# A change to a kernel

A Trainium2 kernel in Tile. Each change is traced through the code before it is run; then its result is given, and at the end why.

## The inputs

From the reference program:

~~~python
D_MODEL = 1024
BATCH = 1
SEQ = 256
DEPTH = 2
GRID_W = 64
CTX_LEN = 256
HEAD_DIM = 64
A_HEADS = 6
A_KV_HEADS = 2
WINDOW = 128
B_HEADS = 4
NA_ROWS = 8
NA_COLS = 16
C_HEADS = 6
C_KV_HEADS = 2
MIX_WIDTH = (A_HEADS + B_HEADS + C_HEADS) * HEAD_DIM
Q_BLOCK = 128
ROPE_BASE = 10000.0
N_EXPERTS = 16
N_EXPERT_GROUPS = 4
TOP_K = 2
D_EXPERT = 512
EXPERT_BLOCK = 512
N_MOD = 6
LN_EPS = 1e-6
QK_EPS = 1e-6
NEG_INF = -1e30
DEEPNORM_ALPHA = (2 * DEPTH) ** 0.25
DEEPNORM_BETA = (8 * DEPTH) ** -0.25
PROJ_SIZES = (A_HEADS * HEAD_DIM, A_KV_HEADS * HEAD_DIM, A_KV_HEADS * HEAD_DIM,
              B_HEADS * HEAD_DIM, B_HEADS * HEAD_DIM, B_HEADS * HEAD_DIM,
              C_HEADS * HEAD_DIM, C_KV_HEADS * HEAD_DIM, C_KV_HEADS * HEAD_DIM)
PROJ_WIDTH = sum(PROJ_SIZES)
VALUE_SLOTS = (2, 5, 8)
kernel_name = 'hybrid_dit_parallel_heads_grouped_moe'
_drawn_inputs = setup_inputs
def setup_inputs(seed: int = 0) -> dict:
    key = jax.random.key(seed)
    ks = jax.random.split(key, 21)
    nrm = jax.random.normal
    f32 = jnp.float32
    col_scale = np.concatenate([np.full((s,), DEEPNORM_BETA if i in VALUE_SLOTS else 1.0, np.float32)
                                for i, s in enumerate(PROJ_SIZES)])
    return {
        'x': nrm(ks[0], (BATCH, SEQ, D_MODEL), f32),
        'c': nrm(ks[1], (BATCH, D_MODEL), f32),
        'ctx': nrm(ks[2], (BATCH, CTX_LEN, D_MODEL), f32),
        'c_ctx': nrm(ks[3], (D_MODEL,), f32),
        'w_in': nrm(ks[4], (DEPTH, D_MODEL, PROJ_WIDTH), f32) * (D_MODEL ** -0.5) * jnp.asarray(col_scale),
        'w_out': nrm(ks[5], (DEPTH, MIX_WIDTH, D_MODEL), f32) * (MIX_WIDTH ** -0.5 * DEEPNORM_BETA),
        'sink': 0.5 * nrm(ks[6], (DEPTH, A_HEADS), f32),
        'rpb': 0.1 * nrm(ks[7], (DEPTH, B_HEADS, 2 * NA_ROWS - 1, 2 * NA_COLS - 1), f32),
        'q_gain': 1.0 + 0.05 * nrm(ks[8], (DEPTH, HEAD_DIM), f32),
        'k_gain': 1.0 + 0.05 * nrm(ks[9], (DEPTH, HEAD_DIM), f32),
        'w_ada': nrm(ks[10], (DEPTH, D_MODEL, N_MOD * D_MODEL), f32) * (0.1 * D_MODEL ** -0.5),
        'b_ada': 0.01 * nrm(ks[11], (DEPTH, N_MOD * D_MODEL), f32),
        'ln1_g': 1.0 + 0.05 * nrm(ks[12], (DEPTH, D_MODEL), f32),
        'ln1_b': 0.01 * nrm(ks[13], (DEPTH, D_MODEL), f32),
        'ln2_g': 1.0 + 0.05 * nrm(ks[14], (DEPTH, D_MODEL), f32),
        'ln2_b': 0.01 * nrm(ks[15], (DEPTH, D_MODEL), f32),
        'w_router': nrm(ks[16], (D_MODEL, N_EXPERTS), f32) * (D_MODEL ** -0.5),
        'router_bias': 0.01 * nrm(ks[17], (N_EXPERTS,), f32),
        'w1': nrm(ks[18], (DEPTH, N_EXPERTS, D_MODEL, D_EXPERT), f32) * (D_MODEL ** -0.5),
        'w3': nrm(ks[19], (DEPTH, N_EXPERTS, D_MODEL, D_EXPERT), f32) * (D_MODEL ** -0.5),
        'w2': nrm(ks[20], (DEPTH, N_EXPERTS, D_EXPERT, D_MODEL), f32) * (D_EXPERT ** -0.5 * DEEPNORM_BETA),
    }
def setup_inputs(seed=0):
    import zlib
    import numpy as np
    out = dict(_drawn_inputs(seed))
    spreads = {}
    factors = {'sink': 38.277, 'rpb': 22.873, 'q_gain': 8.0, 'k_gain': 5.395}
    for name, (base, spread) in spreads.items():
        noise = np.random.default_rng([zlib.crc32(name.encode()), seed]).standard_normal(out[name].shape)
        drawn = base * np.exp(spread * noise) if base else spread * noise
        out[name] = jnp.asarray(drawn.astype(out[name].dtype))
    for name, factor in factors.items():
        out[name] = (out[name] * factor).astype(out[name].dtype)
    return out
~~~

## The kernel

This version passes the check below. Parts that the changes do not touch are left out, as marked.

~~~python
from contextlib import ExitStack
import numpy as np
import concourse.bass as bass
import concourse.tile as tile
from concourse import mybir
from concourse._compat import with_exitstack
F32 = mybir.dt.float32
F32R = mybir.dt.float32r
BF16 = mybir.dt.bfloat16
I32 = mybir.dt.int32
U32 = mybir.dt.uint32
AF = mybir.ActivationFunctionType
ALU = mybir.AluOpType
AX = mybir.AxisListType
PSUM = bass.MemoryType.PSUM
DRAM = bass.MemoryType.DRAM
P = 128
D = 1024
KT = 8
L = 2
NT_LAT = 2
GRID_W = 64
N_TOK = 512
HD = 64
NE = 16
DE = 512
CAP = (96, 60)
ALPHA = float((2 * L) ** 0.25)
EPS = 1e-6
NEG = -1e30
RPB_W = 127
BIG_TOK = 16384.0
RING_A = 3
ADA_EARLY = 2
# ... lines 35 to 40 stand in the diff
MOE_G = (20,)
WARM = (0, 20, 5, 4, 12, 0)
A_ORDER = (0, 3, 1, 4, 2, 5)
CONSTS = {}
_off = 0
for _n, _w in (("ident", 128), ("bmask", 64), ("sel", 2), ("cosx", 128), ("sinx", 128), ("iota", 128),               ("ig", 4), ("ie", 16), ("aux", 5), ("tri", 128), ("maskA", 256), ("ones", 128), ("big", 8)):
    if _n == "tri":
        N_KEEP = _off
    CONSTS[_n] = (_off, _w)
    _off += _w
N_CONST = _off
def const_blob():
# ... lines 53 to 60 left out
    m1 = np.where(i[None, :] >= i[:, None], 0.0, NEG)
    put("maskA", np.concatenate([m0, m1], 1))
# ... lines 63 to 73 left out
    c[0, CONSTS["big"][0]] = BIG_TOK
    put("aux", np.concatenate([i[:, None], np.broadcast_to(P * np.arange(4) - BIG_TOK, (P, 4))], 1))
# ... lines 76 to 80 left out
def layers(ctx: ExitStack, tc: tile.TileContext, x_in, x_ctx, c_in, w_in, w_out, w_ada, rows_in, lnv, sink, gains, rpbp,
           w_router, rbias, w1, w3, w2, consts, ln2c, bcol_in, out, dbg=None):
    nc = tc.nc
    V, S, G, T = nc.vector, nc.scalar, nc.gpsimd, nc.tensor
    def dump(name, ap):
        if dbg is not None and name in dbg:
            nc.sync.dma_start(dbg[name], ap)
    cpool = ctx.enter_context(tc.tile_pool(name="const", bufs=1))
    xpool = ctx.enter_context(tc.tile_pool(name="xs", bufs=1))
    ring = ctx.enter_context(tc.tile_pool(name="ring", bufs=RING_A))
    ringu = ctx.enter_context(tc.tile_pool(name="ringu", bufs=RING_U))
    wsp = ctx.enter_context(tc.tile_pool(name="wsp", bufs=3))
    sm = ctx.enter_context(tc.tile_pool(name="sm", bufs=6))
    dpool = ctx.enter_context(tc.tile_pool(name="dram", bufs=1, space=DRAM))
    cst = cpool.tile([P, N_KEEP], F32, name="cst")
    cT = cpool.tile([P, KT, 2], F32, name="cT")
    S.dma_start(cT, c_in)
    xs = xpool.tile([P, 4, D], F32, name="xs")
# ... lines 99 to 107 left out
    c2 = ringu.tile([P, 2048], F32, tag="wu", name="c2")[:, :N_CONST - N_KEEP]
    S.dma_start(c2, consts[:, N_KEEP:])
# ... lines 110 to 116 left out
    trib, onesb, big = cb("tri"), cb("ones"), cb("big")
# ... lines 118 to 121 left out
    G.tensor_scalar(out=nsink, in0=sinkb, scalar1=-1.0, scalar2=None, op0=ALU.mult)
# ... lines 123 to 136 left out
    S.activation(out=csil[:, :, 0:2], in_=cT, func=AF.Silu)
# ... lines 138 to 141 left out
    keep = {}
    def unit(src, pool=ring, tag="w"):
        t = pool.tile([P, 2048], F32, tag=tag, name="w")
        keep["unit"] = nc.sync.dma_start(t, src)
        return t
    def order(a, b, kind):
        tc.add_manual_dep(a.ins, b.ins.name, mybir.DependencyInfo(kind, mybir.DependencyReason.DATA), reason="order")
    zb = zeros.bitcast(BF16)
    def warm(n, bank, after=None):
        for _ in range(n):
            m = T.matmul(bank[:, 256:512], zb[:, :P], zb, start=True, stop=True)
            if after is not None:
                order(m, after, mybir.DependencyClass.NoSync)
            keep["warm"] = m
    def split_w(w, n=1024, eng=V, pair=None):
# ... lines 157 to 159 left out
        c = S.copy(h, w)
        d = eng.tensor_tensor(out=lo, in0=w, in1=h.bitcast(F32), op=ALU.subtract)
        if "head" in keep:
            first = keep["head"]
            order(c, first.pop(0) if len(first) > 1 else first[0], mybir.DependencyClass.NoSync)
        if "index" in keep and eng is V:
            order(d, keep["index"], mybir.DependencyClass.NoSync)
        return h, lo
    def mm3(out_, ah, al, bh, bl, start, stop):
        T.matmul(out_, ah, bh, start=start, stop=False)
        T.matmul(out_, ah, bl, start=False, stop=False)
        keep["product"] = T.matmul(out_, al, bh, start=False, stop=stop)
    def rsqrt(v, n):
        yi = sm.tile([P, n], I32, tag="rs_i", bufs=2, name="yi")
        V.tensor_scalar(out=yi, in0=v.bitcast(I32), scalar1=1, scalar2=None, op0=ALU.logical_shift_right)
        y = sm.tile([P, n], F32, tag="rs_y", bufs=2, name="y")
        V.tensor_scalar(out=y.bitcast(I32), in0=yi, scalar1=-1.0, scalar2=float(0x5F3759DF), op0=ALU.mult,
                        op1=ALU.add)
        for _ in range(3):
            a = sm.tile([P, n], F32, tag="rs_a", bufs=2, name="a")
            V.tensor_tensor(out=a, in0=y, in1=y, op=ALU.mult)
            b = sm.tile([P, n], F32, tag="rs_b", bufs=2, name="b")
            V.scalar_tensor_tensor(out=b, in0=a, scalar=-0.5, in1=v, op0=ALU.mult, op1=ALU.mult)
            y2 = sm.tile([P, n], F32, tag="rs_y", bufs=2, name="y2")
# ... lines 184 to 186 left out
    def stats(r, after=()):
        st = sm.tile([P, 2, 6], F32, tag="bnst", name="st")
        for j in range(2):
            d = V.bn_stats(out=st[:, j], in_=r[j])
            for a in after:
                order(d, a, mybir.DependencyClass.NoSync)
        mv = sm.tile([P, 2], F32, tag="bnmv", name="mv")
        V.bn_aggr(out=mv, in_=st)
        sd = sm.tile([P, 1], F32, tag="sd", name="sd")
        keep["root"] = S.activation(out=sd, in_=mv[:, 1:2], func=AF.Sqrt, bias=epsc)
        ve = sm.tile([P, 1], F32, tag="ve", name="ve")
        keep["moments"] = V.tensor_scalar(out=ve, in0=mv[:, 1:2], scalar1=EPS, scalar2=None, op0=ALU.add)
        def rstd():
            y = sm.tile([P, 1], F32, tag="ny", name="y")
            V.reciprocal(y, sd)
            a = sm.tile([P, 1], F32, tag="na", name="a")
# ... lines 203 to 205 left out
            nmr = sm.tile([P, 1], F32, tag="nmr", name="nmr")
# ... lines 207 to 219 left out
    def mod_row(l, v, r):
        return modd[l][v].rearrange("(g r) c -> r g c", r=32)[r].partition_broadcast(P)
# ... lines 222 to 230 left out
        acc = ps.tile([P, 512], F32, tag=tag, name="adat")
# ... lines 232 to 239 left out
    def ada(l, v, ps, tag):
# ... lines 241 to 266 left out
        elif v == 4:
# ... lines 268 to 270 left out
            sums = sm.tile([P, 2, 2, NE], F32, tag="rsum", name="sums", bufs=1)
# ... lines 272 to 283 left out
    ysum = [dpool.tile([n * P, D], F32, name=f"ysum{l}") for l, n in enumerate((4, 2))]
# ... lines 285 to 313 left out
        for _ in steps:
# ... lines 315 to 318 left out
        V.tensor_tensor(out=t, in0=sc, in1=lncol[:, 1][:, None, :].to_broadcast([P, 2, KT]), op=ALU.mult)
        V.tensor_tensor(out=sh, in0=sh, in1=t, op=ALU.add)
        V.tensor_tensor(out=sc, in0=sc, in1=lncol[:, 0][:, None, :].to_broadcast([P, 2, KT]), op=ALU.mult)
    def pre_moe(l, sb, sr):
# ... lines 323 to 325 left out
        with ExitStack() as st, ExitStack() as su:
            with ExitStack() as sa:
# ... lines 328 to 436 left out
                u_hl = [[ringu.tile([P, 2048], F32, tag="wu", name="u").bitcast(F32R).rearrange("p (k c) -> p k c", k=KT)
                         for _ in range(2)] for r in range(2)]
                with ExitStack() as sp:
# ... lines 440 to 445 left out
                    if l == 0:
                        early = [ap_.tile([P, 5120], F32, tag=tag, name="early") for tag in ("qkAB", "qkC")]
                        early = [t[:, u * 2048:u * 2048 + 2048] for t in early for u in range(2)]
                        def place(src):
                            if not early:
                                return unit(src)
                            t = early.pop(0)
                            nc.sync.dma_start(t, src)
                            return t
# ... lines 455 to 489 left out
                        t2 = wp.tile([P, 512], F32, tag="wb", name="t2")
# ... lines 491 to 499 left out
                    def finish(grp, t, src, lo, rs=None):
# ... lines 501 to 506 left out
                        if grp == "A" and t < 2:
                            src = rope(src, t, 0, 8, cosx[:, t], sinx[:, t])
                        elif grp == "C":
                            for h0, h1, i in ((0, 6, 0), (6, 8, 2)):
# ... lines 511 to 513 left out
                                dst = src[:, h0 * HD:h1 * HD].rearrange("p (h d) -> p h d", d=HD)
# ... lines 515 to 581 left out
                                sq = wp.tile([P, 512], F32, tag="wb", name="sq")
# ... lines 583 to 623 left out
                with ExitStack() as sp:
# ... lines 625 to 627 left out
                    o_hl = [ringu.tile([P, 2048], F32, tag="wu", name="o").bitcast(F32R).rearrange(
                        "p (x k c) -> p x k c", x=2, k=KT) for _ in range(n_out)]
# ... lines 630 to 650 left out
                    for t in range(n_out):
                        for a in range(0, KT, 4):
# ... lines 653 to 656 left out
                            oh = o_hl[t][:, 0, a:a + 4]
# ... lines 658 to 667 left out
            rt = sr.enter_context(tc.tile_pool(name="rt", bufs=1, side="right"))
            bcp = st.enter_context(tc.tile_pool(name="bc", bufs=1, side="right"))
            tmp = st.enter_context(tc.tile_pool(name="tmp", bufs=2, side="right"))
            ringb = sb.enter_context(tc.tile_pool(name="ringb", bufs=RING_B))
# ... lines 672 to 692 left out
                hl = ringb.tile([P, 2048], F32, tag="wb", name="hl") if kt in early else wos.tile(
                    [P, 2048], F32, tag=f"hl{kt}", name="hl")
# ... lines 695 to 699 left out
            def product(t, n, kt, acc):
# ... lines 701 to 703 left out
            def residual(t, n, z, acc):
                V.tensor_tensor(out=z[:, half[n]], in0=acc, in1=mods[t // 2][0][:, half[n]], op=ALU.mult)
                V.scalar_tensor_tensor(out=z[:, half[n]], in0=xs[:, t, half[n]], scalar=ALPHA, in1=z[:, half[n]],
                                       op0=ALU.mult, op1=ALU.add)
            def post_norm(t, z):
                _, gg, bb = mods[t // 2]
                mean, rstd = stats([z[:, h] for h in half])
                u2 = tmp.tile([P, D], F32, tag="u2", name="u2")
                if t < n_out - 1:
# ... lines 713 to 721 left out
                    S.activation(out=xs[:, t], in_=z, func=AF.Identity, scale=y, bias=nmr)
                else:
                    y, nmr = rstd()
                    order(S.activation(out=sm.tile([P, 1], F32, tag="sd", name="sigmoid"), in_=epsc, func=AF.Sigmoid),
                          keep["root"], mybir.DependencyClass.NoSync)
                    S.activation(out=xs[:, t], in_=z, func=AF.Identity, scale=y, bias=nmr)
                    order(G.tensor_tensor(out=u2, in0=xs[:, t], in1=gg, op=ALU.mult), keep["normed"],
# ... lines 729 to 732 left out
                keep["late"] = eng.tensor_tensor(out=xs[:, t], in0=xs[:, t], in1=lg, op=ALU.mult)
                keep["normed"] = eng.tensor_tensor(out=xs[:, t], in0=xs[:, t], in1=lb, op=ALU.add)
                S.dma_start(ysum[l][t * P:(t + 1) * P], xs[:, t])
                return z, mean, y
            def router(t, z, mean, y):
                r = t // 2
                for hf in range(2):
                    tp = pt2.tile([P, 512], F32, tag="tp", name="ztp")
                    for k in range(4):
                        kt = hf * 4 + k
                        T.transpose(tp[:, k * P:(k + 1) * P], z[:, kt * P:(kt + 1) * P], ident)
                    zt = tmp.tile([P, 512], F32, tag="zt", name="zt")
                    S.copy(zt, tp)
                    for k in range(4):
                        kt = hf * 4 + k
                        keep["logits"] = T.matmul(lgt[:, t * NE:(t + 1) * NE], zt[:, k * P:(k + 1) * P], wsc[:, r, kt],
                                                  start=(kt == 0), stop=(kt == 7))
                lo = aff[:, t]
                ms = sm.tile([P, NE], F32, tag="ms", name="ms", bufs=2)
# ... lines 752 to 755 left out
            for t in range(n_out):
                acc = [pp.tile([P, 512], F32, tag="acc", name="oacc") for n in range(2)]
                z = tmp.tile([P, D], F32, tag="z", name="z")
                if t == 0:
                    for kt in range(KT):
                        ws.append(w_half(kt))
                        for n in range(2):
                            product(t, n, kt, acc[n])
# ... lines 764 to 783 left out
            warm(WARM[0], lgt, keep["product"])
            router(*before)
            S.activation(out=aff, in_=aff, func=AF.Sigmoid)
            dump(f"x1_{l}", xs)
            dump(f"aff{l}", aff)
        return ringb, rt, u2d, aff
    def route(l, aff, nt, mp, ps):
        cap = CAP[l]
# ... lines 792 to 794 left out
        gs, g2 = tt("gs", [P, nt, 8]), tt("g2", [P, nt, 4])
        G.memset(gs, 4 * NEG)
        V.tensor_tensor(out=sel, in0=aff, in1=rbb[:, None, :].to_broadcast(sh), op=ALU.add)
        s4 = sel.rearrange("p t (g e) -> p (t g) e", e=4)
        hi, lo = tt("hi", [P, nt * 4, 2]), tt("lo", [P, nt * 4, 2])
        V.tensor_tensor(out=hi, in0=s4[:, :, 0::2], in1=s4[:, :, 1::2], op=ALU.max)
        V.tensor_tensor(out=lo, in0=s4[:, :, 0::2], in1=s4[:, :, 1::2], op=ALU.min)
        g2f = g2.rearrange("p t g -> p (t g)")
        h1 = tt("h1", [P, nt * 4])
        V.tensor_tensor(out=h1, in0=hi[:, :, 0], in1=hi[:, :, 1], op=ALU.min)
        V.tensor_tensor(out=g2f, in0=lo[:, :, 0], in1=lo[:, :, 1], op=ALU.max)
        V.tensor_tensor(out=hi[:, :, 0], in0=hi[:, :, 0], in1=hi[:, :, 1], op=ALU.max)
        V.tensor_tensor(out=g2f, in0=g2f, in1=h1, op=ALU.max)
        V.tensor_tensor(out=gs[:, :, 0:4], in0=hi[:, :, 0].rearrange("p (t g) -> p t g", g=4), in1=g2, op=ALU.add)
        def top(src, key):
            m8, i8 = tt(f"m8{key}", [P, nt, 8]), tt(f"i8{key}", [P, nt, 8], U32)
            for t in range(nt):
                V.max(out=m8[:, t], in_=src[:, t])
            for t in range(nt):
                V.max_index(out=i8[:, t], in_max=m8[:, t], in_values=src[:, t])
# ... lines 815 to 817 left out
        gi = top(gs, "g")
        off = tt("off", [P, nt, 4])
        V.tensor_tensor(out=off, in0=cc("ig")[:, None, :].to_broadcast([P, nt, 4]),
                        in1=gi[:, :, 0:1].to_broadcast([P, nt, 4]), op=ALU.not_equal)
        V.scalar_tensor_tensor(out=s4, in0=off.rearrange("p t g -> p (t g)").unsqueeze(2).to_broadcast([P, nt * 4, 4]),
                               scalar=NEG, in1=s4, op0=ALU.mult, op1=ALU.add)
        ei = top(sel, "e")
        ohs = []
        for k in range(2):
            oh = tt(f"oh{k}")
            V.tensor_tensor(out=oh, in0=cc("ie")[:, None, :].to_broadcast(sh), in1=ei[:, :, k:k + 1].to_broadcast(sh),
                            op=ALU.is_equal)
            ohs.append(oh)
        nr = nt // 2
        aux = tt("auxg", [P, nt, NE, 2 + 3 * nr], BF16)
        if nr > 1:
            G.memset(aux, 0.0)
        ic = cc("aux")
        G.tensor_copy(aux[:, :, :, 0], ic[:, 0:1].unsqueeze(2).to_broadcast(sh))
        G.tensor_copy(aux[:, :, :, 1], ic[:, 1:1 + nt].unsqueeze(2).to_broadcast(sh))
        ohb = tt("ohb", sh, BF16)
        V.tensor_tensor(out=ohb, in0=ohs[0], in1=ohs[1], op=ALU.add)
        pp = ps.tile([P, 512], F32, tag="ix", name="posp")
        for t in range(nt):
            for t0 in range(t + 1):
                T.matmul(pp[:, t * NE:(t + 1) * NE], trib if t0 == t else onesb, ohb[:, t0], start=(t0 == 0),
                         stop=(t0 == t))
        for t in range(nt):
            T.matmul(pp[:, 128:128 + NE], onesb, ohb[:, t], start=(t == 0), stop=(t == nt - 1))
        chosen, gsum = tt("chosen"), tt("gsum", [P, nt])
        V.tensor_tensor(out=chosen, in0=aff, in1=ohb, op=ALU.mult)
        V.reduce_sum(out=gsum, in_=chosen, axis=AX.X)
        V.reciprocal(gsum, gsum)
        gate = tt("gate")
        V.tensor_tensor(out=gate, in0=chosen, in1=gsum.unsqueeze(2).to_broadcast(sh), op=ALU.mult)
        for k in range(3):
            for r in range(nr):
                c = slice(2 * r, 2 * r + 2)
                part = aux[:, c, :, 2 + 3 * r + k]
# ... lines 857 to 859 left out
        posm = tt("posm")
        V.tensor_scalar(out=posm, in0=ohb, scalar1=-1.0, scalar2=4096.0, op0=ALU.add, op1=ALU.mult)
        V.tensor_tensor(out=posm, in0=posm, in1=pp[:, 0:nt * NE].rearrange("p (t e) -> p t e", e=NE), op=ALU.add)
        dump(f"posm{l}", posm)
        most, most_i = tt("most", [P, 1]), tt("most_i", [P, 1], I32)
        counts = tt("counts", [P, NE])
        V.tensor_copy(counts, pp[:, 128:128 + NE])
        V.reduce_max(out=most, in_=counts, axis=AX.X)
        V.tensor_copy(most_i, most)
        return posm, aux, counts, most_i
    class Experts:
        def __init__(self, l, nt, u2d, m1, m2, ps1, ps2):
            self.m1 = m1
# ... lines 873 to 906 stand in the diff
            lo = pool.tile([P, kk, P], F32R, tag=tag + "l", name="lo")
            for a in range(0, kk, 4):
                tp = self.ps2.tile([P, 512], F32, tag="tp", name="tp")
                for k in range(4):
                    d = T.transpose(tp[:, k * P:k * P + cap], src[:cap, (a + k) * P:(a + k + 1) * P], ident[:cap, :cap])
                    if after is not None:
                        order(d, after, mybir.DependencyClass.NoSync)
                tv = tp.rearrange("p (k c) -> p k c", k=4)[:, :, :cap]
                keep["moved"] = S.copy(h[:, a:a + 4, :cap], tv)
                keep["rest"] = V.tensor_tensor(out=lo[:, a:a + 4, :cap], in0=tv, in1=h[:, a:a + 4, :cap].bitcast(F32),
                                               op=ALU.subtract)
            return h, lo
        def up(self, m, x, pieces, pairs={}):
            cap = self.cap
            xh, xl = x
            a = self.ps1.tile([P, 512], F32, tag=f"h{m}", name="hacc")
# ... lines 923 to 932 left out
            hs = self.m2.tile([P, DE], F32, tag="hs", name="hs")
            S.activation(out=hs[:cap], in_=a[:cap], func=AF.Silu)
            return hs
        def gated(self, hs, a):
            V.tensor_tensor(out=hs[:self.cap], in0=hs[:self.cap], in1=a[:self.cap], op=ALU.mult)
            return hs
        def result(self, hs, pieces, pairs={}):
            cap = self.cap
            hh, hlo = self.transposed(hs, DE, "g", after=keep["warm"] if pairs else None)
            if pairs:
                keep["index"], keep["head"] = keep["rest"], [keep["moved"]]
            acc = [self.ps1.tile([P, 512], F32, tag=f"y{n}", name="yacc") for n in range(2)]
            for k in range(4):
                wh, wl = pieces[k] if k in pairs else split_w(pieces[k], eng=G if 20 + k in MOE_G else V)
                for n in range(2):
                    mm3(acc[n][:cap], hh[:, k, :cap], hlo[:, k, :cap], wh[:, half[n]], wl[:, half[n]],
                        start=(k == 0), stop=(k == 3))
            return acc
        def gates(self, gs):
            g = self.m2.tile([P, D], F32, tag="gt", name="gt", bufs=1)
            order(G.tensor_scalar(out=g[:self.cap], in0=self.bcs[0][:self.cap], scalar1=gs[:self.cap, 0:1], scalar2=None,
                                  op0=ALU.mult), keep["gather"], mybir.DependencyClass.NoSync)
            if self.nt > 2:
# ... lines 956 to 965 stand in the diff
                else:
                    S.copy(y[:cap, half[n]], acc[n][:cap])
            if not soon:
                G.tensor_tensor(out=y[:cap], in0=y[:cap], in1=g[:cap], op=ALU.mult)
            G.indirect_dma_start(dst, bass.IndirectOffsetOnAxis(ap=ii[:cap], axis=0), y[:cap], None,
                                 bounds_check=self.nt * P - 1, oob_is_err=False, compute_op=ALU.add)
    def moe(l, ringb, rt, u2d, aff, nt, sb, ahead):
        cap = CAP[l]
        with ExitStack() as st:
            mp = st.enter_context(tc.tile_pool(name="moe", bufs=1, side="right"))
            m1 = st.enter_context(tc.tile_pool(name="moe1", bufs=2))
            m2 = st.enter_context(tc.tile_pool(name="moe2", bufs=2))
            ps1 = st.enter_context(tc.tile_pool(name="ps1", bufs=1, space=PSUM))
            ps2 = st.enter_context(tc.tile_pool(name="ps2", bufs=2, space=PSUM))
            spare = ps1.tile([P, 512], F32, name="spare")
            warm(WARM[1], spare, keep["logits"])
            posm, aux, counts, most = route(l, aff, nt, rt, ps1)
            ex = Experts(l, nt, u2d, m1, m2, ps1, ps2)
            ex.bcs = [xs[:, r] for r in range(2)] if l < L - 1 else [mp.tile([P, D], F32, name="bcm")]
            order_of_use = [(w1, 0), (w3, 0)] + [we for e in range(NE) for we in ((w1, e + 1), (w2, e), (w3, e + 1))
# ... lines 986 to 1021 stand in the diff
                    order(a, b, mybir.DependencyClass.NoSync)
                for i, d in enumerate(recent[PACE[0]:PACE[1]]):
                    order(d, keep["u2 written"], mybir.DependencyClass.NoSync)
# ... lines 1025 to 1031 stand in the diff
                rounds = m2.tile([P, NE], I32, name="rounds", bufs=1)
                V.memset(rnd, 0.0)
                n_max = -(-nt * P // cap) - 1
                for r in range(n_max):
                    V.scalar_tensor_tensor(out=rnd, in0=counts, scalar=float((r + 1) * cap), in1=rnd, op0=ALU.is_gt,
                                           op1=ALU.add)
                V.tensor_copy(rounds, rnd)
                with tc.For_i(0, NE, 1) as e:
                    class Quarters:
# ... lines 1041 to 1047 stand in the diff
                                                    for _ in range(2)])
                    pc = m2.tile([P, nt], F32, tag="pc", name="pc", bufs=1)
                    V.tensor_copy(pc, posm[:, :, bass.ds(e, 1)].rearrange("p t o -> p (t o)"))
                    axe = m2.tile([P, nt, 2 + 3 * nt // 2], BF16, tag="axe", name="axe", bufs=1)
                    V.tensor_copy(axe, aux[:, :, bass.ds(e, 1)].rearrange("p t o c -> p t (o c)"))
                    n = nc.values_load(rounds[0:1, bass.ds(e, 1)], min_val=0, max_val=n_max)
                    with tc.For_i(0, n, 1):
                        V.tensor_scalar(out=pc, in0=pc, scalar1=-float(cap), scalar2=None, op0=ALU.add)
# ... lines 1056 to 1064 stand in the diff
            with tc.high_priority():
                x = ex.transposed(toks[0][0], D, "x", after=keep["warm"])
            keep["index"] = keep["rest"]
            hs = ex.up(0, x, first)
            del keep["index"]
            for e in range(NE):
                xn = ex.transposed(toks[e + 1][0], D, "x") if e + 1 < NE else None
                pairs = {}
                if e == NE - 1:
                    pairs = {2: [m1.tile([P, KT, P], F32R, tag=tag, name=tag).rearrange("p k c -> p (k c)")
                                 for tag in ("xh", "xl")]}
                    more = {0: [m1.tile([P, D], F32, tag="xg", name="xg").bitcast(F32R) for _ in range(2)]}
                hs = ex.gated(hs, ex.up(1, x, load(), pairs))
                if e + 2 < NE:
                    toks.append(ex.tokens(posm[:, :, e + 2], aux[:, :, e + 2]))
                if e == NE // 2 and l == L - 1:
                    norm = [xs[:, 2 + i] for i in range(2)]
                    for i, tl in enumerate(norm):
                        order(G.dma_start(tl.rearrange("p (g c) -> p g c", g=4), ln_row(l, 2 + i)), keep["gather"],
# ... lines 1084 to 1086 left out
                hn = ex.up(0, xn, load())
                ex.add(ex.result(hs, load()), *toks[e][1:3], ysum[l], e == NE - 2)
                x, hs = xn, hn
            oht = rt.tile([P, D], F32, tag="xg", name="oht")[:, :nt * P].bitcast(F32R).rearrange("p (t c) -> p t c", c=P)
            tp = ps2.tile([P, 1024], BF16, tag="tp", name="tp")
            for t in range(nt):
                T.transpose(tp[:cap, t * P:(t + 1) * P], toks[-1][3][:, t], identb)
            V.tensor_copy(oht[:cap].rearrange("p t c -> p (t c)"), tp[:cap, :nt * P])
            yu = [ringb.tile([P, 2048], F32, tag="wb", name="yu") for _ in range(nt // 2)]
            ys = [yu[t // 2][:, t % 2 * D:t % 2 * D + D] for t in range(nt)]
            piece = load()
            g = ex.gates(toks[-1][1])
            parts = [ringu.tile([P, 2048], F32R, tag="wu", name="parts") for _ in range(nt - nt // 4)]
            parts = [u[:, i * D:i * D + D] for u in parts for i in range(2)]
            if nt > 2:
                parts += [m1.tile([P, KT, P], F32R, tag=tag, name=tag).rearrange("p k c -> p (k c)") for tag in ("xh", "xl")]
            heads, rests = [], []
            for t in range(nt):
                keep["sums"] = nc.sync.dma_start(ys[t], ysum[l][t * P:(t + 1) * P])
                heads.append(S.copy(parts[2 * t], ys[t]))
                rests.append((G if t in (1, 2) else V).tensor_tensor(out=parts[2 * t + 1], in0=ys[t],
# ... lines 1108 to 1110 left out
            warm(WARM[4], spare, keep["product"])
            acc = ex.result(hs, piece, more)
            del keep["index"], keep["head"]
            last_product = keep["product"]
            ahead(order)
            yl = ringb.tile([P, 2048], F32, tag="wb", name="yl")
            yl = [yl[:, i * D:i * D + D].bitcast(F32R) for i in range(2)]
            yt = m2.tile([P, D], F32, tag="y", name="yt")
            for n in range(2):
                hh, lo = [y[:cap, half[n]] for y in yl]
                V.tensor_tensor(out=yt[:cap, half[n]], in0=acc[n][:cap], in1=g[:cap, half[n]], op=ALU.mult)
                head = S.copy(hh, yt[:cap, half[n]])
                d = V.tensor_tensor(out=lo, in0=yt[:cap, half[n]], in1=hh.bitcast(F32), op=ALU.subtract)
            if nt > 2:
                order(heads[3], head, mybir.DependencyClass.NoSync)
                order(rests[3], d, mybir.DependencyClass.NoSync)
            order(S.activation(out=sm.tile([P, 1], F32, tag="sd", name="sqrt"), in_=epsc, func=AF.Sqrt), head,
                  mybir.DependencyClass.NoSync)
            def summed(t):
                if t == 2:
                    acc = [ps1.tile([P, 512], F32, tag="ix", name="racc"), spare]
                else:
                    pool, tags = ((ps1, ("h0", "h1")), (ps2, ("tp", "tp")), None, (ps1, ("y0", "y1")))[t]
                    acc = [pool.tile([P, 512], F32, tag=tag, name="racc") for tag in tags]
                for n in range(2):
                    for i, part in enumerate(parts[2 * t:2 * t + 2]):
                        keep["summed"] = T.matmul(acc[n], identr, part[:, half[n]], start=i == 0, stop=False)
                        order(keep["summed"], last_product, mybir.DependencyClass.NoSync)
                return acc
            accs, ready = [summed(t) for t in range(2)], []
            warm(WARM[5], spare, keep["summed"])
            for t in range(nt):
                acc = accs[t] if t < 2 else summed(t)
                for n in range(2):
                    for i in range(2):
                        T.matmul(acc[n], oht[:cap, t], yl[i][:cap, half[n]], start=False, stop=i == 1)
                mean, rstd = stats(acc, ([keep["moments"]] if t > 0 else []) + ready[t - 2:t - 1])
                if l < L - 1:
                    y, nmr = rstd()
                    ready.append(keep["stats"])
                    if t == nt - 1:
                        V.tensor_scalar(out=xs[:, t, half[1]], in0=acc[1], scalar1=mean, scalar2=y, op0=ALU.subtract,
                                        op1=ALU.mult)
                    for n in range(1 if t == nt - 1 else 2):
                        S.activation(out=xs[:, t, half[n]], in_=acc[n], func=AF.Identity, scale=y, bias=nmr)
                else:
# ... lines 1157 to 1160 left out
                    y, _ = rstd()
# ... lines 1162 to 1166 left out
            dump(f"x2_{l}", xs)
    for l in range(L):
        with ExitStack() as sb, ExitStack() as sr:
            ringb, rt, u2d, aff = pre_moe(l, sb, sr)
            def ahead(order):
                if l == 0:
                    for u in range(RING_A):
                        first_units.append(unit(w_in[1, u]))
                        order(keep["unit"], keep["sums"], mybir.DependencyClass.NoSync)
            moe(l, ringb, rt, u2d, aff, 2 if l == L - 1 else 4, sb, ahead)
def arrange(inp):
# ... lines 1178 to 1194 left out
    tok = lambda a: cont(a.reshape(2, P, D).transpose(1, 0, 2))
    out["x"] = tok(f("x"))
    out["ctx"] = tok(f("ctx"))
    cs = np.stack([f("c").reshape(D), f("c_ctx").reshape(D)])
# ... lines 1199 to 1201 left out
    pairs_of_rows = lambda a, n: cont(a.reshape(a.shape[:-2] + (n, 2, P, D)).swapaxes(-3, -2)).reshape(
        a.shape[:-2] + (n, P, 2048))
    out["w_out"] = pairs_of_rows(f("w_out")[:, rows], 4)
    wa = f("w_ada").reshape(L, D, 6, D).transpose(0, 2, 1, 3)
    out["w_ada"] = pairs_of_rows(wa, 4)
    out["w_ada"][0, :2] = wa[0, :2].reshape(2, KT, P, 4, 256).transpose(0, 3, 2, 1, 4).reshape(2, 4, P, 2048)
    vec = np.concatenate([f("b_ada").reshape(L, 6, D), f("ln1_g")[:, None], f("ln1_b")[:, None]], 1)
# ... lines 1209 to 1221 left out
    out["w2"] = pairs_of_rows(f("w2"), 2)
# ... lines 1223 to 1225 left out
ORDER = ["x", "ctx", "c", "w_in", "w_out", "w_ada", "rows", "lnv", "sink", "gains", "rpb", "w_router", "router_bias",
         "w1", "w3", "w2", "consts", "ln2c", "bcol"]
def kernel(**inputs):
# ... lines 1229 to 1233 left out
    for name in ORDER:
        a = np.ascontiguousarray(arr[name])
        feeds[f"in_{name}_dram"] = a
        args.append(nc.dram_tensor(f"in_{name}_dram", a.shape, mybir.dt.from_np(a.dtype), kind="ExternalInput").ap())
    args.append(nc.dram_tensor("out_0_dram", (256, D), F32, kind="ExternalOutput").ap())
# ... lines 1239 to 1242 left out
~~~

## The check

Each version is built for the chip and then run in the instruction-level simulator with its race detector on. The run must end, and the outputs must be finite and agree with the reference within bounds. A version can fail by a data race, a semaphore race, a deadlock, NaN or inf, wrong values, a read of memory that it has not written, or a refusal by the build. The simulator fills memory that was never written with NaN and refuses most reads of bytes that still belong to an earlier tile. Tile gives a tile its slot at its first write; tiles of one tag take their slots in the order in which the code first writes them, while other ready work may be reordered; a deadlock over slots is found when the kernel is built.

## Change 1, to the kernel above

~~~diff
--- before.py
+++ after.py
@@ -35,6 +35,7 @@
 RING_U = 4
 RING_B = 4
 XS_UNIT = 1
+Y_UNIT = 1
 DEPTH = 4
 PACE = (10, 11)
 G_SPLITS = 4
@@ -873,34 +874,41 @@
             self.l, self.nt, self.cap, self.u2d = l, nt, CAP[l], u2d
             self.m2, self.ps1, self.ps2 = m2, ps1, ps2
         def tokens(self, pm, ax):
-            return self.fetched(*self.slots(pm, ax, self.ps1.tile([P, 512], F32, tag="ix", name="ix")))
-        def slots(self, pm, ax, ix, pool=None):
+            ix = self.ps1.tile([P, 512], F32, tag="ix", name="ix")
+            oh = self.slots(pm)
+            self.sums(oh, ax, ix, 0, 2 + 3 * self.nt // 2)
+            gs = self.tokens_gates(ix)
+            xg, ii = self.fetched(ix)
+            return xg, gs, ii, oh
+        def slots(self, pm, pool=None):
             nt, cap = self.nt, self.cap
             oh = (pool or self.m1).tile([P, nt, cap], BF16, tag="oh", name="oh")
             V.tensor_tensor(out=oh, in0=cc("iota")[:, None, :cap].to_broadcast([P, nt, cap]),
                             in1=pm.unsqueeze(2).to_broadcast([P, nt, cap]), op=ALU.is_equal)
-            n = 2 + 3 * nt // 2
-            gx = ix if pool is None else self.ps1.tile([P, 512], F32, tag="ix", name="gx")
-            for a, b, to in ((0, 2, ix), (2, n, gx)) if pool else ((0, n, ix),):
-                T.matmul(to[:cap, a:b], onesb[:, :cap], big[:, a:b], start=True, stop=False)
-                for t in range(nt):
-                    keep["product"] = T.matmul(to[:cap, a:b], oh[:, t], ax[:, t, a:b], start=False, stop=(t == nt - 1))
-            return oh, ix, gx
-        def fetched(self, oh, ix, gx, pool=None):
+            return oh
+        def sums(self, oh, ax, ix, a, b):
+            nt, cap = self.nt, self.cap
+            T.matmul(ix[:cap, a:b], onesb[:, :cap], big[:, a:b], start=True, stop=False)
+            for t in range(nt):
+                keep["product"] = T.matmul(ix[:cap, a:b], oh[:, t], ax[:, t, a:b], start=False, stop=(t == nt - 1))
+        def tokens_gates(self, ix):
+            nt, cap = self.nt, self.cap
+            gs = sm.tile([P, 2], F32, tag="gs", name="gs")
+            V.tensor_reduce(out=gs[:cap, :nt // 2], in_=ix[:cap, 2:2 + 3 * nt // 2].rearrange("p (r k) -> p r k", k=3),
+                            axis=AX.X, op=ALU.add)
+            return gs
+        def fetched(self, ix, pool=None):
             nt, cap = self.nt, self.cap
             ii = sm.tile([P, 1], I32, tag="ixi", name="ii")
             fi = sm.tile([P, 1], F32, tag="fi", name="fi")
             V.tensor_reduce(out=fi[:cap], in_=ix[:cap, 0:2], axis=AX.X, op=ALU.add)
             keep["found"] = V.tensor_copy(ii[:cap], fi[:cap])
-            gs = sm.tile([P, 2], F32, tag="gs", name="gs")
-            V.tensor_reduce(out=gs[:cap, :nt // 2], in_=gx[:cap, 2:2 + 3 * nt // 2].rearrange("p (r k) -> p r k", k=3),
-                            axis=AX.X, op=ALU.add)
             xg = (pool or self.m1).tile([P, D], F32, tag="xg", name="xg")
             G.memset(xg[:cap], 0.0)
             keep["gather"] = G.indirect_dma_start(xg[:cap], None, self.u2d,
                                                   bass.IndirectOffsetOnAxis(ap=ii[:cap], axis=0),
                                                   bounds_check=nt * P - 1, oob_is_err=False)
-            return xg, gs, ii, oh
+            return xg, ii
         def transposed(self, src, n, tag, after=None):
             kk, cap, pool = n // P, self.cap, self.m1 if tag == "x" else self.m2
             h = pool.tile([P, kk, P], F32R, tag=tag + "h", name="h")
@@ -956,10 +964,10 @@
                 V.scalar_tensor_tensor(out=g[:self.cap], in0=self.bcs[1][:self.cap], scalar=gs[:self.cap, 1:2],
                                        in1=g[:self.cap], op0=ALU.mult, op1=ALU.add)
             return g
-        def add(self, acc, gs, ii, dst, soon=False):
+        def add(self, acc, gs, ii, dst, soon=False, place=None):
             cap = self.cap
             g = self.gates(gs)
-            y = self.m2.tile([P, D], F32, tag="y", name="y")
+            y = self.m2.tile([P, D], F32, tag="y", name="y") if place is None else place("y")
             for n in range(2):
                 if soon:
                     V.tensor_tensor(out=y[:cap, half[n]], in0=acc[n][:cap], in1=g[:cap, half[n]], op=ALU.mult)
@@ -986,36 +994,51 @@
                                                  if we[0] is w2 or we[1] < NE]
             order_of_use = [w[l, e, u] for w, e in order_of_use for u in range(2)]
             n_slots = RING_A + RING_U + RING_B
-            recent, units = [], []
+            n_first = n_slots + XS_UNIT + Y_UNIT
+            loading = [i for i in range(n_slots + Y_UNIT) if not Y_UNIT or i != 3]
+            loading += [3] * Y_UNIT + list(range(n_slots + Y_UNIT, len(order_of_use)))
+            recent, units, used = [], {}, []
             def eunit():
                 i = len(recent)
-                if i == n_slots and XS_UNIT:
-                    t = xs[:, 2:4].rearrange("p t c -> p (t c)")
+                src = order_of_use[loading[i]]
+                if i == n_slots and Y_UNIT:
+                    t = [m2.tile([P, D], F32, tag="y", name="w") for _ in range(2)]
+                    for k in range(2):
+                        d = nc.sync.dma_start(t[k], src[:, k * 1024:k * 1024 + 1024])
                 else:
-                    j = (i - (i > n_slots and XS_UNIT)) % n_slots
-                    pool = (ring, "w") if j < RING_A else (ringb, "wb") if 0 <= j - RING_A - RING_U + 1 < RING_B else (
-                        ringu, "wu")
-                    t = pool[0].tile([P, 2048], F32, tag=pool[1], name="w")
-                d = nc.sync.dma_start(t, order_of_use[i])
+                    if i == n_first - 1 and XS_UNIT:
+                        t = xs[:, 2:4].rearrange("p t c -> p (t c)")
+                    else:
+                        j = i if i < n_slots else (i - XS_UNIT - Y_UNIT) % n_slots
+                        pool = (ring, "w") if j < RING_A else (ringb, "wb") if 0 <= j - RING_A - RING_U + 1 < RING_B else (
+                            ringu, "wu")
+                        t = pool[0].tile([P, 2048], F32, tag=pool[1], name="w")
+                    d = nc.sync.dma_start(t, src)
+                    t = [t[:, k * 1024:k * 1024 + 1024] for k in range(2)]
                 recent.append(d)
                 if i == n_first:
                     order(d, first_gather, mybir.DependencyClass.Sync)
                 if i >= n_first:
                     order(d, recent[i - DEPTH], mybir.DependencyClass.Sync)
-                units.append(t)
+                units[loading[i]] = t
             def load():
-                while len(units) < 2:
-                    eunit()
-                us = [units.pop(0) for _ in range(2)]
-                return [u[:, i * 1024:i * 1024 + 1024] for u in us for i in range(2)]
-            n_first = n_slots + XS_UNIT
+                qs = []
+                for _ in range(2):
+                    i = len(used)
+                    while i not in units:
+                        eunit()
+                    qs += units[i]
+                    used.append(i)
+                return qs
             for _ in range(n_first):
                 eunit()
             first = load()
             for i in range(2):
                 first[i] = split_w(first[i], eng=G)
             with tc.high_priority():
-                toks = [ex.fetched(*ex.slots(posm[:, :, 0], aux[:, :, 0], spare, rt), pool=rt)]
+                o0 = ex.slots(posm[:, :, 0], rt)
+                ex.sums(o0, aux[:, :, 0], spare, 0, 2)
+                x0, i0 = ex.fetched(spare, rt)
                 first_gather = keep["gather"]
                 mark = G.memset(sm.tile([P, 1], F32, tag="mark", name="mark", bufs=1), 0.0)
                 for a, b in ((keep["late"], keep["found"]), (mark, first_gather)):
@@ -1025,7 +1048,7 @@
                 for d in recent[PACE[1]:]:
                     order(d, mark, mybir.DependencyClass.Sync)
             for r in range(nt // 2):
-                order(G.dma_start(ex.bcs[r].rearrange("p (g c) -> p g c", g=4), mod_row(l, 3, r)), first_gather,
+                order(S.dma_start(ex.bcs[r].rearrange("p (g c) -> p g c", g=4), mod_row(l, 3, r)), first_gather,
                       mybir.DependencyClass.NoSync)
             with tc.If(nc.values_load(most[0:1, 0:1], min_val=0, max_val=nt * P) > cap):
                 rnd = m2.tile([P, NE], F32, name="rnd", bufs=1)
@@ -1041,7 +1064,7 @@
                         def __init__(self, w):
                             self.w = w
                         def __getitem__(self, i):
-                            t = m2.tile([P, D], F32, tag="y", name="wo")
+                            t = m2.tile([P, D], F32, tag="gt", name="wo", bufs=1)
                             src = self.w[l, bass.ds(e, 1), i // 2].rearrange("o p c -> (o p) c")
                             nc.sync.dma_start(t, src[:, i % 2 * 1024:i % 2 * 1024 + 1024])
                             return split_w(t, pair=[m1.tile([P, D], F32, tag="xg", name="wos").bitcast(F32R)
@@ -1056,9 +1079,14 @@
                         xg, gs, ii = ex.tokens(pc, axe)[:3]
                         x = ex.transposed(xg, D, "x")
                         hs = ex.gated(ex.up(0, x, Quarters(w1)), ex.up(1, x, Quarters(w3)))
-                        ex.add(ex.result(hs, Quarters(w2)), gs, ii, ysum[l])
+                        ex.add(ex.result(hs, Quarters(w2)), gs, ii, ysum[l],
+                               place=lambda name: m1.tile([P, D], F32, tag="xg", name=name))
             with tc.high_priority():
-                S.activation(out=sm.tile([P, 1], F32, tag="sd", name="silu")[:cap], in_=toks[0][1][:cap, 0:1], func=AF.Silu)
+                ix = ps1.tile([P, 512], F32, tag="ix", name="ix")
+                ex.sums(o0, aux[:, :, 0], ix, 2, 2 + 3 * nt // 2)
+                gs = ex.tokens_gates(ix)
+                toks = [(x0, gs, i0, o0)]
+                S.activation(out=sm.tile([P, 1], F32, tag="sd", name="silu")[:cap], in_=gs[:cap, 0:1], func=AF.Silu)
             warm(WARM[2], spare, keep["product"])
             toks.append(ex.tokens(posm[:, :, 1], aux[:, :, 1]))
             warm(WARM[3], spare, keep["product"])
~~~

### Trace

1. The hunks in order.
- `Y_UNIT = 1`: a constant.
- `tokens`, `slots`, `sums`, `tokens_gates`, `fetched`: the old pair is split. This touches PSUM `ix` and `spare`, and the tags `oh`, `gs`, `ixi`, `fi`, `xg`.
- `add`: optional `place` for the `y` tile.
- `eunit`/`load`: list `loading`, dict `units`, list `used`. One unit goes to two `m2` tiles of tag `y`, and `n_first` becomes 13.
- First fetch: only columns 0:2 are summed, into `spare`.
- `ex.bcs` loads: from `G.dma_start` to `S.dma_start`.
- Overflow branch: `Quarters` uses tag `gt`; the result uses `m1` tag `xg`.
- After the `If`: columns 2:n are summed in a new `ix`, then `gs`, `toks`, the Silu.

2. Index map. `n_slots` = 3+4+4 = 11. `loading` is 0,1,2,4,...,11 at positions 0..10, 3 at position 11, then 12, 13, ... . `order_of_use` has 48 weights times 2 = 96 entries, and `loading` holds 11+1+84 = 96. Does each weight reach its reader? `load` takes `i = len(used)` and reads `units[i]`, keyed by `loading[i]`. Indices 0, 1 go to `first`; 2, 3 to `up(1)` of expert 0; 4, 5 to the next `up(0)`; 6, 7 to `result`. Calls total 2 + 15*6 + 4 = 96. From position 12 on, position equals index, so one `eunit` satisfies the `while`. The values match.

3. Slot reuse. Positions 0-2 use `ring`, 3-5 and 10 `ringu`, 6-9 `ringb`, 11 tag `y`, 12 `xs[:, 2:4]`. Position 13 has j=(13-2)%11=0 and replaces index 0. Position 16 has j=3 and replaces index 4. Position 19 (j=6) replaces index 7, position 23 (j=10) replaces index 11, position 24 (j=0) replaces index 13. Each replaced unit is consumed before its replacement, so the middle has no cycle. `order(d, recent[i - DEPTH], ...)` points backwards: 13 to 9.

4. Tail, layer 0. Index 94 has j=92%11=4 and 95 has j=5, both `ringu`. Under the old map 95 had j=94%11=6, in `ringb`. Now `ringu` is asked for two units of `piece` plus `nt - nt//4` = 3 tiles of `parts`, five tiles for four slots. Is that a deadlock? The third `parts` tile serves t=2 and waits for index 94 or 95; index 94 is freed when `piece[0]` and `piece[1]` are split. `piece[1]` is split inside `ex.result(hs, piece, more)`. There `keep["head"]` is the copy from `transposed(hs, ...)` and `keep["index"]` its subtraction; neither reads `parts`. `last_product` does not need `parts` either. Only t=3 is tied, by `order(heads[3], head, ...)`, and its tiles come from `m1`. The last copies of t=2 can follow the splits, and `summed(2)` is called later still. Lines 1108 to 1110, where `piece[0]` must be split, are left out; no printed line shows an order there behind `heads[2]`.

5. The other tail tags. `ringb` needs two `yu` and one `yl`, three of four, even while t=2's `ys` stays held. `ring` gets index 90 (j=0), 91 and 92, all consumed before `ahead` needs them. In layer 1, `parts` is 2 tiles and `piece` 2, exactly four. The squeeze delays t=2 without a visible cycle.

6. Tag `y`. Both slots hold index 3 across the `If`. Does anything inside the `If` want `y`? `Quarters` now takes `gt`, and `add` takes `place("y")`, an `xg` tile of `m1`. Outside, the next `y` writer is `add` of expert 0, later in code than `ex.up(1, x, load(), pairs)`, which splits index 3. The two DMAs write columns 0:1024 and 1024:2048 of `src` to `t[0]` and `t[1]`; both are whole [128, 1024] tiles. Only the second DMA gets the edge to `mark`; Tile tracks both writes for their readers, so that edge is pacing only.

7. Overflow branch. `gt` has one slot: each `Quarters` tile is read by `split_w` and freed before the next. `gates` takes `gt` after the last. `m1` `xg` has two: the gathered rows are freed by `transposed`, the pair by its `mm3`, then `y` takes a slot once the last products end. Before the `If`, `x0` is in `rt`, so no `m1` `xg` is pinned. Shapes are [P, D] of 4 bytes everywhere. No cycle.

8. PSUM sums. `ex.sums(o0, ..., spare, 0, 2)` starts with `start=True` and adds four `oh` products. Warm matmuls also use `start=True` in that bank, at 256:512. By the Trainium skill's PSUM page, such a matmul clears the whole bank's bits, so one inside the group would lose the sum. Can one fall there? `WARM[1]` = 20 are earlier in code and write the same tile `spare`, and two TensorE instructions on one bank of a tile get queue order. The next five are ordered behind `keep["product"]`, now the last gate product, placed after the `If`. The group stays whole.

9. Deferred gates. `ix` columns 2:8 (layer 0) or 2:5 are opened by `big[:, 2:n]` with start and read by `tokens_gates` over the same columns. `fetched` reads only 0:2 of `spare`, written earlier. `ix` has one slot: `posp` is read into `posm` and `counts` before the `If`, and the branch's tile dies in the loop. `o0` is in `rt` tag `oh`; the keys in `route` are `oh0`, `oh1`, `ohb`, and the `m1` tiles of tag `oh` are another pool. `aux` also lives in `rt`. `i0` sits in `ixi` with six slots, and the loop needs one. `toks[0]` is (x0, gs, i0, o0), in the order that `toks[e][1:3]` and `[0][0]` expect.

10. `tokens` for other experts returns `xg, gs, ii, oh`. The sums over 0:n are one group as before. `keep["found"]` and `keep["gather"]` are set before `first_gather` reads them.

11. `S.dma_start` into `ex.bcs`. In layer 0 the targets are `xs[:, 0]` and `xs[:, 1]`, read earlier by the `ysum` store and normalisation work. The NoSync edge to a gather on the Pool queue gives no completion order, but none is needed: the gather touches `xg`, and Tile orders the true reads of `xs` by semaphore. `gates` reads `bcs` as tracked data. The DMA page allows plain copies from ACT but not casts; the targets are F32, and `modd`'s declaration is left out. Does ACT waiting on these close a cycle? The gather depends on `posm`, not on later ACT work.

12. `mark` and pacing. `recent[PACE[1]:]` is now positions 11 and 12, both waiting on `mark`, which is issued after the gather. The gather needs no expert weight, so the SP queue is released.

13. Space: no tag gains slots or size; `gt`, `xg` and `y` keep [P, D].

14. Weighing. The riskiest new access is the third `parts` tile competing with indices 94 and 95 in `ringu`; it closes on `ex.result(hs, piece, more)`, whose splits need nothing from t=2. The two `y` slots held across the `If` close on `place` and the `gt` tag. No certain fault was met, so the forecast is a pass, with a slot deadlock in the tail as the main remaining risk.

Verdict before the run: it passes the check (chance of passing: 77 in 100).

### Result

The version passed the check.

## Why change 1 passed

A near version deadlocked:

~~~text
DeadlockException: Deadlock detected!
Tile wo_3558 (needed by I-3559, InstDMACopy from kernel.py::1055) is waiting for a slot of tag 'y' of pool 'moe2' (bufs=2); all of that tag's slots are held by wo_3534, wo_3546.
Tile wos_3537 (needed by I-3539, InstTensorTensor from kernel.py::161) is waiting for a slot of tag 'xg' of pool 'moe1' (bufs=2); all of that tag's slots are held by wos_3536, xg_3512.
If the tiles on a line above must be live at the same time, raise bufs= for their tag or give some of them another tag.
  line 1252, in kernel: with tile.TileContext(nc, schedule_with_timeline_sim=True) as tc:
~~~

From that version to this one (the hunks that bear on the fault; 3 others are left out):

~~~diff
--- before.py
+++ after.py
@@ -964,8 +965,8 @@
                                        in1=g[:self.cap], op0=ALU.mult, op1=ALU.add)
             return g
-        def add(self, acc, gs, ii, dst, soon=False):
+        def add(self, acc, gs, ii, dst, soon=False, place=None):
             cap = self.cap
             g = self.gates(gs)
-            y = self.m2.tile([P, D], F32, tag="y", name="y")
+            y = self.m2.tile([P, D], F32, tag="y", name="y") if place is None else place("y")
             for n in range(2):
                 if soon:
@@ -994,15 +995,25 @@
             order_of_use = [w[l, e, u] for w, e in order_of_use for u in range(2)]
             n_slots = RING_A + RING_U + RING_B
-            recent, units = [], []
+            n_first = n_slots + XS_UNIT + Y_UNIT
+            loading = [i for i in range(n_slots + Y_UNIT) if not Y_UNIT or i != 3]
+            loading += [3] * Y_UNIT + list(range(n_slots + Y_UNIT, len(order_of_use)))
+            recent, units, used = [], {}, []
             def eunit():
                 i = len(recent)
-                if i == n_slots and XS_UNIT:
-                    t = xs[:, 2:4].rearrange("p t c -> p (t c)")
+                src = order_of_use[loading[i]]
+                if i == n_slots and Y_UNIT:
+                    t = [m2.tile([P, D], F32, tag="y", name="w") for _ in range(2)]
+                    for k in range(2):
+                        d = nc.sync.dma_start(t[k], src[:, k * 1024:k * 1024 + 1024])
                 else:
-                    j = (i - (i > n_slots and XS_UNIT)) % n_slots
-                    pool = (ring, "w") if j < RING_A else (ringb, "wb") if 0 <= j - RING_A - RING_U + 1 < RING_B else (
-                        ringu, "wu")
-                    t = pool[0].tile([P, 2048], F32, tag=pool[1], name="w")
-                d = nc.sync.dma_start(t, order_of_use[i])
+                    if i == n_first - 1 and XS_UNIT:
+                        t = xs[:, 2:4].rearrange("p t c -> p (t c)")
+                    else:
+                        j = i if i < n_slots else (i - XS_UNIT - Y_UNIT) % n_slots
+                        pool = (ring, "w") if j < RING_A else (ringb, "wb") if 0 <= j - RING_A - RING_U + 1 < RING_B else (
+                            ringu, "wu")
+                        t = pool[0].tile([P, 2048], F32, tag=pool[1], name="w")
+                    d = nc.sync.dma_start(t, src)
+                    t = [t[:, k * 1024:k * 1024 + 1024] for k in range(2)]
                 recent.append(d)
                 if i == n_first:
@@ -1023,7 +1037,7 @@
                 first[i] = split_w(first[i], eng=G)
             with tc.high_priority():
-                oh = ex.slots(posm[:, :, 0], rt)
-                ex.sums(oh, aux[:, :, 0], spare, 0, 2)
-                xg, ii = ex.fetched(spare, rt)
+                o0 = ex.slots(posm[:, :, 0], rt)
+                ex.sums(o0, aux[:, :, 0], spare, 0, 2)
+                x0, i0 = ex.fetched(spare, rt)
                 first_gather = keep["gather"]
                 mark = G.memset(sm.tile([P, 1], F32, tag="mark", name="mark", bufs=1), 0.0)
@@ -1051,5 +1065,5 @@
                             self.w = w
                         def __getitem__(self, i):
-                            t = m2.tile([P, D], F32, tag="y", name="wo")
+                            t = m2.tile([P, D], F32, tag="gt", name="wo", bufs=1)
                             src = self.w[l, bass.ds(e, 1), i // 2].rearrange("o p c -> (o p) c")
                             nc.sync.dma_start(t, src[:, i % 2 * 1024:i % 2 * 1024 + 1024])
@@ -1066,10 +1080,11 @@
                         x = ex.transposed(xg, D, "x")
                         hs = ex.gated(ex.up(0, x, Quarters(w1)), ex.up(1, x, Quarters(w3)))
-                        ex.add(ex.result(hs, Quarters(w2)), gs, ii, ysum[l])
+                        ex.add(ex.result(hs, Quarters(w2)), gs, ii, ysum[l],
+                               place=lambda name: m1.tile([P, D], F32, tag="xg", name=name))
             with tc.high_priority():
                 ix = ps1.tile([P, 512], F32, tag="ix", name="ix")
-                ex.sums(oh, aux[:, :, 0], ix, 2, 2 + 3 * nt // 2)
+                ex.sums(o0, aux[:, :, 0], ix, 2, 2 + 3 * nt // 2)
                 gs = ex.tokens_gates(ix)
-                toks = [(xg, gs, ii, oh)]
+                toks = [(x0, gs, i0, o0)]
                 S.activation(out=sm.tile([P, 1], F32, tag="sd", name="silu")[:cap], in_=gs[:cap, 0:1], func=AF.Silu)
             warm(WARM[2], spare, keep["product"])
~~~

The easiest break is a Python name. `with tc.If(...)` and `with tc.For_i(...)` open no new scope, so `xg, gs, ii = ex.tokens(pc, axe)[:3]` in the overflow branch rebinds names of `moe`.

The near version stored expert 0's rows and indices as `xg, ii` before the branch and built `toks = [(xg, gs, ii, oh)]` after it. `toks[0][0]` was then the branch's gather tile, of tag `xg` in `m1`. `ex.transposed(toks[0][0], ...)` reads it after the `If`, so it could not be released inside.

The message fits: `wos_3537` waits for a slot of `xg` (bufs=2) held by `wos_3536` and `xg_3512`. The latter is the branch's gather, since the fetch before the branch takes its tile from `rt`. `split_w` needs two `wos` tiles at once and finds one slot. The `y` line is likely downstream: `wo_3534` and `wo_3546` await their splits.

Here `x0, i0 = ex.fetched(spare, rt)` and `toks = [(x0, gs, i0, o0)]` keep expert 0's tiles apart; `gs` is assigned again after the branch. The kernel before the change was protected by building the `toks` list before the `If`.

The new `y` unit holds both `y` slots across the `If`; `tag="gt"` in `Quarters` and `place=` keep the branch off them. The rule, tiles live together need separate slots, comes from the message.

The trace in hindsight. Steps 7 and 9 decided it. Step 7 has "x0 is in `rt`, so no `m1` `xg` is pinned" and step 9 checks the tuple `(x0, gs, i0, o0)`, but neither notes that the branch rebinds `xg` and `ii`, the very fault of the near version. Step 6 and step 7 do close the held `y` slots.

Step 8 is false in "adds four `oh` products" as a general count: `range(nt)` gives four in layer 0 and two in layer 1.

Step 4 left lines 1108 to 1110 open; the pass settles that the five `ringu` requests for four slots make no cycle at build. Step 11 left `modd`'s declaration unseen; the build accepted the ACT loads. The bank argument of step 8 is settled for the simulated run; nothing here ran on a chip.

To carry over. When a tile made before a `tc.If` or `tc.For_i` block is first used after it, check that no assignment inside the block reuses its Python name. A rebound name that is used after the branch without being assigned again makes a branch tile live past the branch and pins its slot.
